# Two-layer decoder with retention heads, pooling, Strassen projections and gated embeddings

A Trainium2 kernel in Tile, and a series of changes to it. Each change is traced through the code, then its result is given.

The kernel runs two decoder layers over 576 token columns, 512 for the prompt and 64 for eight samples. For most matrix products each fp32 operand is split into a high and a low float32r part, and the product is formed from three TensorE passes that accumulate in PSUM; the large projections use Strassen-style block sums. `head` scores the prompt, reads and updates the retention state and normalises, while `pool_group` computes windowed means, and intermediate results go through DRAM tiles such as `m_dram` and `proj_dram`. SBUF tiles come from tagged slots, from the numbered `m` slots, or from `Ring` objects that rotate over those. Tile's dependency tracking orders the engines and DMAs, with a few extra edges from `order` and `after_all`.

## The inputs

The reference program's inputs, by name, type and shape:

~~~text
x_prompt: float32 [1, 512, 2048]
x_sample: float32 [8, 8, 2048]
state_ret: float32 [2, 8, 4, 256, 256]
state_pool: float32 [2, 8, 15, 1024]
p_prompt: float32 [2, 1, 512, 256]
p_sample: float32 [2, 8, 8, 256]
w_in: float32 [2, 2048, 6144]
w_pool: float32 [2, 4, 256, 256]
pool_scale: float32 [2, 1024]
w_out: float32 [2, 2048, 2048]
pre_g: float32 [2, 2048]
post_g: float32 [2, 2048]
w_ple: float32 [2, 256, 2048]
ple_g: float32 [2, 2048]
w_ple_gate: float32 [2, 2048, 2048]
b_ple_gate: float32 [2, 2048]
~~~

## The kernel

This version passes the check below. Parts that the changes do not touch are left out, as marked.

~~~python
from contextlib import ExitStack
import concourse.bass as bass
import concourse.tile as tile
from concourse import mybir
from concourse._compat import with_exitstack
F32 = mybir.dt.float32
F32R = mybir.dt.float32r
I32 = mybir.dt.int32
AF = mybir.ActivationFunctionType
ALU = mybir.AluOpType
PSUM = bass.MemoryType.PSUM
P = 128
L = 2
KT = 16
NP = 512
NB = 8
NS = 8
NT = NP + NB * NS
HN = NT // 2
QN = NT // 4
NH = 4
DK = 256
WINDOWS = (2, 4, 8, 16)
BUF = 15
SEG = BUF + NS
EW = BUF + NP + NB * SEG
EPS = 1e-6
HB = 32
def half(ap, h):
    return ap[:, h * HN:(h + 1) * HN]
@with_exitstack
def decoder_kernel(ctx: ExitStack, tc: tile.TileContext, a, decay8):
    nc = tc.nc
    sb = ctx.enter_context(tc.tile_pool(name="sb", bufs=1))
    ps = ctx.enter_context(tc.tile_pool(name="ps", bufs=2, space=PSUM))
    BUFS = {"raw": 2, "wh": 5, "wl": 5, "S": 3, "long": 4, "tmp": 4, "d": 4, "part": 4, "x": 4, "u": 6, "g": 2, "smp": 2, "es": 2}
    def buf(tag, shape=(P, NT), dt=F32):
        return sb.tile(list(shape), dt, tag=tag, name=tag, bufs=BUFS.get(tag, 1))
    def slot(i, shape=(P, NT), dt=F32):
        return sb.tile(list(shape), dt, tag=f"m{i}", name=f"m{i}", bufs=1)
    class Ring:
        def __init__(self, first, n):
            self.first, self.n, self.i = first, n, 0
        def tile(self, shape=(P, NT), dt=F32):
            t = slot(self.first + self.i, shape, dt)
            self.i = (self.i + 1) % self.n
            return t
    def tmp():
        return buf("tmp")
    def load_const(name, shape):
        t = sb.tile(shape, F32, name="c_" + name)
        nc.sync.dma_start(out=t, in_=a[name])
        return t
    ones = sb.tile([P, 32], F32, name="ones")
    nc.vector.memset(ones, 1.0)
    pick = sb.tile([P, 4, P], F32, name="pick")
# ... lines 57 to 59 left out
    own_rows = sb.tile([P, 4], F32, name="own_rows")
    nc.vector.memset(own_rows, 0.0)
    for r in range(4):
        nc.vector.memset(own_rows[32 * r:32 * r + 32, r:r + 1], 1.0)
    def dram(name, n=KT):
        return [tc.dram_tile([P, NT], F32, name=f"{name}{i}") for i in range(n)]
    x_dram, m_dram = dram("x"), [dram(f"m{l}") for l in range(L)]
    ple_dram = [dram(f"ple{l}") for l in range(L)]
    gate_dram = [dram(f"gate{l}") for l in range(L)]
    operand_dram = [[tc.dram_tile([P, NT], F32R, name=f"operand{l}_{i}") for i in range(28)] for l in range(L)]
    proj_dram = [dram(f"proj{l}", 48) for l in range(L)]
    def split(hi, lo, src, scale=None):
        if scale is None:
            nc.scalar.copy(hi, src)
            return nc.vector.tensor_tensor(out=lo, in0=src, in1=hi.bitcast(F32), op=ALU.subtract)
        else:
            nc.scalar.activation(hi, src, AF.Copy, scale=scale)
            return nc.vector.scalar_tensor_tensor(
                out=lo, in0=src, scalar=scale, in1=hi.bitcast(F32), op0=ALU.mult, op1=ALU.subtract
            )
    last_split = [None]
    def load_weights(src):
        raw = buf("raw", (P, 16, P))
        nc.sync.dma_start(out=raw, in_=src)
        return raw
    def split_part(src):
        hi = buf("wh", (P, 4, P), F32R)
        lo = buf("wl", (P, 4, P), F32R)
        last_split[0] = split(hi, lo, src)
        return hi, lo
    def split_weights(raw, first, n):
        parts = [split_part(raw[:, c:c + 4]) for c in range(first, first + n, 4)]
        return [(parts[k // 4][0][:, k % 4], parts[k // 4][1][:, k % 4]) for k in range(n)]
    def mm3(out, wh, wl, xh, xl, start, stop, **kw):
        nc.tensor.matmul(out, wh, xh, start=start, stop=False, **kw)
        nc.tensor.matmul(out, wh, xl, start=False, stop=False, **kw)
        nc.tensor.matmul(out, wl, xh, start=False, stop=stop, **kw)
    def acc_tile():
        return ps.tile([P, 512], F32, tag="acc", name="acc", bufs=4)
    def mix_tile():
        return ps.tile([P, 512], F32, tag="po", name="po", bufs=2)
    def bank(shape):
        return ps.tile(list(shape), F32, tag="pb", name="pb", bufs=2)
    def gemm(w, xs, new=acc_tile, by_half=False):
        acc = [new()[:, :HN] for _ in range(2)]
        n = len(w)
        for hs in ((0,), (1,)) if by_half else ((0, 1),):
            for i, ((wh, wl), (xh, xl)) in enumerate(zip(w, xs)):
                for passno, (u, v) in enumerate(((wh, xh), (wh, xl), (wl, xh))):
                    for h in hs:
                        nc.tensor.matmul(
                            acc[h], u, v[:, h * HN:(h + 1) * HN],
                            start=(i == 0 and passno == 0), stop=(i == n - 1 and passno == 2),
                        )
        return acc
    def operand_set():
        return {n: [] for n in ("b11", "b12", "t1", "t2", "t3", "t4", "b21", "b22", "src")}
    def order(ops):
        stack = ExitStack()
        for at in ("tail", "tail_act"):
            if at in ops:
                stack.enter_context(tc.issue_after(ops[at].ins))
        return stack
    def own_slots(j):
        return [(lambda dims, i=i: slot(i, dims, F32R)) for i in (j, 4 + 2 * j, 5 + 2 * j, 12 + 2 * j, 13 + 2 * j, 20 + 2 * j, 21 + 2 * j)]
    def early_slots(j):
        return [(lambda dims, i=i: slot(i, dims, F32R)) for i in (j, 16 + 2 * j, 17 + 2 * j, 12 + 2 * j, 13 + 2 * j, 20 + 2 * j, 21 + 2 * j)]
    def spare_slots(j):
        tags = 3 * ["part"] + 2 * ["g"] + ["mask", "long"] if j else ["part"] + 6 * ["u"]
        return [(lambda dims, tag=tag: buf(tag, dims, F32R)) for tag in tags]
    def blocks(xs, pairs=range(4), ops=None, slots=own_slots, plain=None, gain=lambda k: None):
        ops = operand_set() if ops is None else ops
        new, x1 = {}, {}
        for j in pairs:
            new[j] = iter(slots(j))
            with order(ops):
                x1[j] = xs(2 * j)
            o = next(new[j])((P, 2, HN))
            split(o[:, 0], o[:, 1], x1[j][:, :HN], gain(2 * j))
            ops["b11"].append((o[:, 0], o[:, 1]))
            if plain:
                o = buf(plain, (P, 2, HN), F32R)
                split(o[:, 0], o[:, 1], x1[j][:, HN:], gain(2 * j))
                ops["b12"].append((o[:, 0], o[:, 1]))
        for j in pairs:
            with order(ops):
                x2 = xs(2 * j + 1)
            hi, lo = next(new[j])((P, NT)), next(new[j])((P, NT))
            split(hi, lo, x2, gain(2 * j + 1))
            ops["b21"].append((hi[:, :HN], lo[:, :HN]))
            ops["b22"].append((hi[:, HN:], lo[:, HN:]))
            ops["src"].append((x1[j], x2, new[j]))
        return ops
    def block_sums(eng, x1, x2, t12, t34):
        b11, b12 = x1[:, :HN], x1[:, HN:]
        b21, b22 = x2[:, :HN], x2[:, HN:]
        eng.tensor_tensor(out=t12[:, :HN], in0=b12, in1=b11, op=ALU.subtract)
        eng.tensor_tensor(out=t12[:, HN:], in0=b22, in1=t12[:, :HN], op=ALU.subtract)
        eng.tensor_tensor(out=t34[:, :HN], in0=b22, in1=b12, op=ALU.subtract)
        return eng.tensor_tensor(out=t34[:, HN:], in0=b21, in1=t12[:, HN:], op=ALU.subtract)
    def sums_of_blocks(ops, pairs=range(4), tag="u", engines=None, sums=None):
        for j in pairs:
            x1, x2, new = ops["src"][j]
            eng = engines[j] if engines else nc.vector
            if sums:
                t12, t34 = sums(2 * j), sums(2 * j + 1)
            else:
                t12, t34 = (buf(tag) for _ in range(2))
                with order(ops):
                    last = block_sums(eng, x1, x2, t12, t34)
                if eng is nc.vector:
                    ops["tail"] = last
            for src, n1, n2 in ((t12, "t1", "t2"), (t34, "t3", "t4")):
                hi, lo = next(new)((P, NT)), next(new)((P, NT))
                split(hi, lo, src)
                ops[n1].append((hi[:, :HN], lo[:, :HN]))
                ops[n2].append((hi[:, HN:], lo[:, HN:]))
        return ops
    def operands(xs, pairs=range(4), ops=None, tag="u", slots=own_slots):
        ops = operand_set() if ops is None else ops
        for j in pairs:
            blocks(xs, [j], ops, slots)
            sums_of_blocks(ops, [j], tag)
        return ops
    def plain_unit(raw, ops, d0, d1):
        for d, quads in ((d0, (0, 1)), (d1, (2, 3))):
            acc = [acc_tile()[:, :HN] for _ in range(2)]
            for i, quad in enumerate(quads):
                wh, wl = split_part(raw[:, 4 * quad:4 * quad + 4])
                if quad == 1:
                    ops["tail"] = last_split[0]
                for j in range(4):
                    xs = [ops[n][j] for n in (("b11", "b12") if i == 0 else ("b21", "b22"))]
                    for passno in range(3):
                        w = wl if passno == 2 else wh
                        for h in range(2):
                            nc.tensor.matmul(
                                acc[h], w[:, j], xs[h][passno == 1],
                                start=(i == 0 and j == 0 and passno == 0), stop=(i == 1 and j == 3 and passno == 2),
                            )
            for h in range(2):
                ops["tail_act"] = nc.scalar.copy(half(d, h), acc[h])
            yield
    def unit(raw, ops, d0, d1, first, eng):
        a11, a12, a21, a22 = (raw[:, 4 * i:4 * i + 4] for i in range(4))
        def combine(x, y, op, eng):
            s = buf("S", (P, 4, P))
            eng.tensor_tensor(out=s, in0=x, in1=y, op=op)
            return s
        def product(out, w, xs, start):
            wh, wl = split_part(w)
            for j, (xh, xl) in enumerate(xs):
                mm3(out, wh[:, j], wl[:, j], xh, xl, start and j == 0, j == 3, skip_group_check=True)
        def put(dst, src):
            if first:
                ops["tail_act"] = nc.scalar.copy(dst, src)
            else:
                nc.vector.tensor_tensor(out=dst, in0=dst, in1=src, op=ALU.add)
        def add(dst, src):
            return nc.vector.tensor_tensor(out=dst, in0=dst, in1=src, op=ALU.add)
        p, q = acc_tile()[:, :HN], acc_tile()[:, :HN]
# ... lines 221 to 242 left out
    def run_units(units):
        prev = None
        for u in units:
            next(u)
            if prev:
                next(prev, None)
            next(u)
            prev = u
        next(prev, None)
    def token_sums(sums, src, start, stop):
        for q in range(4):
            nc.tensor.matmul(sums[32 * q:32 * q + 32], ones, src[:, q * QN:(q + 1) * QN], start=start, stop=stop)
    def together(sums, srcs, start, stop):
        for i, src in enumerate(srcs):
            for q in range(4):
                mm = nc.tensor.matmul(
                    sums[32 * q:32 * q + 32], ones, src[:, q * QN:(q + 1) * QN],
                    start=start and i == 0, stop=stop and i == len(srcs) - 1,
                )
                if q == i == 0:
                    after_all(mm, [last_square[0]])
    def rsqrt(out, srcs, n, sums=None):
        if sums is None:
            sums = mix_tile()[:, :QN]
            for i, src in enumerate(srcs):
                token_sums(sums, src, i == 0, i == len(srcs) - 1)
        v, t, r = (w[:, i * QN:(i + 1) * QN] for w in (tmp(),) for i in range(3))
        nc.vector.tensor_scalar(v, sums, 1.0 / n, EPS, op0=ALU.mult, op1=ALU.add)
        nc.vector.tensor_scalar(r.bitcast(I32), v.bitcast(I32), 1, None, op0=ALU.logical_shift_right)
        nc.vector.tensor_scalar(r.bitcast(I32), r.bitcast(I32), -1.0, float(0x5F3759DF), op0=ALU.mult, op1=ALU.add)
        for _ in range(3):
            nc.vector.scalar_tensor_tensor(out=t, in0=r, scalar=-0.5, in1=r, op0=ALU.mult, op1=ALU.mult)
            nc.vector.tensor_tensor(out=t, in0=t, in1=v, op=ALU.mult)
            nc.vector.scalar_tensor_tensor(out=r, in0=t, scalar=1.5, in1=r, op0=ALU.add, op1=ALU.mult)
        for h in range(2):
            rows = mix_tile()[:, :HN]
            for q in (2 * h, 2 * h + 1):
                nc.tensor.matmul(rows[:, (q % 2) * QN:(q % 2 + 1) * QN], pick[:, q], r, start=True, stop=True)
            nc.scalar.copy(half(out, h), rows)
    last_square = [None]
    def after_all(ins, others):
        for other in others:
            tc.add_manual_dep(
                ins.ins, other.ins.name, mybir.DependencyInfo(mybir.DependencyClass.Sync, mybir.DependencyReason.DATA),
                reason="one burst",
            )
    def square(out, src):
        if isinstance(src, list):
            for h in range(2):
                last_square[0] = nc.scalar.activation(half(out, h), src[h], AF.Square)
        else:
            nc.scalar.activation(out, src, AF.Square)
    def square_into(acc, src, first):
        if first:
            square(acc, src)
        else:
            sq = tmp()
            square(sq, src)
            nc.vector.tensor_tensor(out=acc, in0=acc, in1=sq, op=ALU.add)
    warm = buf("mask", (P, 2, P))
    nc.gpsimd.memset(warm, 0.0)
    idle = bank((P, P))
    for _ in range(12):
        nc.tensor.matmul(idle, warm[:, 0], warm[:, 1], start=True, stop=True)
    vec = {"pre_g": sb.tile([P, L, KT], F32, name="c_pre_g")}
    nc.scalar.dma_start(out=vec["pre_g"], in_=a["pre_g"])
    consts = {}
    def load_tables():
        for n in ("post_g", "ple_g", "b_gate"):
            vec[n] = load_const(n, [P, L, KT])
        vec["pool_scale"] = load_const("pool_scale", [P, L, 8])
        consts["ident"] = load_const("ident", [P, P])
        consts["kdec"] = load_const("kdec", [P, NH, 4])
        consts["qdec_s"] = load_const("qdec_s", [P, NH, NS])
        consts["kdec_s"] = load_const("kdec_s", [P, NH, NS])
        consts["mask_s"] = load_const("mask_s", [P, NH, 64])
        consts["invcnt"] = load_const("invcnt", [P, 4, 16])
    def retention_state(l, h, s0_ring, qrep, kst, vst, po_s):
        for bg in range(2):
            s0s, loads = [], []
            for r in range(4):
                s0 = buf("x", (P, 2, DK)) if bg else s0_ring.tile((P, 2, DK))
                loads.append(nc.sync.dma_start(out=s0, in_=a["state_ret"][l, 4 * bg + r, h].rearrange("(t p) e -> p t e", p=P)))
                s0s.append(s0)
            for dt in range(2):
                for r in range(4):
                    b = 4 * bg + r
                    mm = nc.tensor.matmul(
                        po_s[32 * r:32 * r + 32, bg], qrep[:, dt, b * 32:b * 32 + 32], s0s[r][:, dt],
                        start=(dt == 0), stop=(dt == 1),
                    )
                    if dt == 0 and r == 0:
                        after_all(mm, loads)
            for r2 in range(2):
                kz = buf("u", (P, 2, DK), F32R)
                for i in range(2):
                    r = 2 * r2 + i
                    nc.scalar.activation(kz[:, i], kst[:, bg].bitcast(F32), AF.Copy, scale=own_rows[:, r:r + 1])
                for i in range(2):
                    r = 2 * r2 + i
                    s0 = s0s[r]
                    sp = bank((P, 2, DK))
                    for dt in range(2):
                        nc.tensor.matmul(sp[:, dt], kz[:, i, dt * P:(dt + 1) * P], vst[:, bg], start=True, stop=True)
                    nc.vector.scalar_tensor_tensor(out=s0, in0=s0, scalar=decay8[h], in1=sp, op0=ALU.mult, op1=ALU.add)
                    nc.sync.dma_start(out=a["new_ret_s"][l, 4 * bg + r, h].rearrange("(t p) e -> p t e", p=P), in_=s0)
# ... lines 349 to 354 left out
    def in_first(l, raws, ops):
        ss = buf("long") if l == 0 else stats["ss"]
        if l == 0:
            x, key = {}, ("in1", pairs[0])
            raws[key] = buf("raw", (P, 16, P))
            for quad, ks in enumerate(((0,), (2, 4, 6), (1,), (3, 5, 7))):
                if quad < 2:
                    cols = slice(4 * quad, 4 * quad + 4)
                    nc.sync.dma_start(out=raws[key][:, cols], in_=a["w_in1"][l, pairs[0], :, cols])
                for k in ks:
                    x[k] = buf("x" if len(x) < 4 else "part")
                    nc.sync.dma_start(out=x[k], in_=a["x"][:, k])
            nc.sync.dma_start(out=raws[key][:, 8:], in_=a["w_in1"][l, pairs[0], :, 8:])
        def gain(k):
            return vec["pre_g"][:, l, k:k + 1]
        FIRST = 8
        r2 = []
        def rest(k):
            if l == 0:
                t = buf("x")
                nc.sync.dma_start(out=t, in_=a["x"][:, k])
                square_into(ss, t, k == 0)
            t = buf("x")
            nc.sync.dma_start(out=t, in_=a["x"][:, k + 8] if l == 0 else x_dram[k + 8])
            if l == 0:
                square_into(ss, t, False)
            hi, lo = (slot(28 + 2 * k + i, (P, NT), F32R) for i in range(2))
            split(hi, lo, t, scale=vec["pre_g"][:, l, k + 8:k + 9])
            r2.append((hi, lo))
        def tables():
            rB = buf("long")
            rsqrt(rB, [ss], KT * P)
            cos, sin = buf("long"), buf("long")
            nc.sync.dma_start(out=cos, in_=a["cos"])
            nc.sync.dma_start(out=sin, in_=a["sin"])
            nc.vector.tensor_tensor(out=cos, in0=cos, in1=rB, op=ALU.mult)
            nc.vector.tensor_tensor(out=sin, in0=sin, in1=rB, op=ALU.mult)
            return r2, rB, cos, sin
        if ops is None:
            ops = blocks(lambda k: x[k], plain="tmp", gain=gain)
        out = []
        n_plain = 2 if l == 0 else 1
        keys = [("in1", p) for p in pairs] + [("in2", p) for p in pairs[:2]]
        def step(i, pr):
            fetch(l, raws, keys[i:i + 2])
            d = buf("d"), buf("d")
            if i < n_plain:
                yield from plain_unit(raws.pop(("in1", pr)), ops, d[0], d[1])
            else:
                if i == n_plain:
                    if l == 0:
                        for k in range(8):
                            nc.vector.tensor_scalar(x[k], x[k], gain(k), None, op0=ALU.mult)
                    sums_of_blocks(ops, range(2 * l, 4), engines=(nc.vector, nc.vector, nc.gpsimd, nc.gpsimd))
                yield from unit(raws.pop(("in1", pr)), ops, d[0], d[1], True, nc.vector if i >= 6 else nc.gpsimd)
            fetch(l, raws, keys[i + 2:i + 3])
            for c in range(2):
                nc.sync.dma_start(out=proj_dram[l][2 * pr + c], in_=d[c])
            if i == 3 and l == 0:
                load_tables()
            with order(ops):
                if FIRST <= i < FIRST + 8:
                    rest(i - FIRST)
                if i == FIRST + 8:
                    out.append(tables())
        run_units(step(i, pr) for i, pr in enumerate(pairs))
        return out[0]
    def fetch(l, raws, keys):
        for key in keys:
            if key not in raws:
                src = {"in1": "w_in1", "in2": "w_in2", "out": "w_out", "gate1": "w_gate1", "gate2": "w_gate2"}[key[0]]
                ap = a[src][l]
                for i in key[1:]:
                    ap = ap[i]
                raws[key] = load_weights(ap)
    def in_phase(l, raws, r2, rB, cos, sin):
# ... lines 431 to 445 left out
        def rotary(pr):
            x = [rot_ring.tile() for _ in range(2)]
            u = [buf("d") for _ in range(2)]
            for i, t in enumerate(columns(pr)):
                nc.vector.tensor_tensor(out=x[i], in0=t, in1=cos, op=ALU.mult)
                nc.vector.tensor_tensor(out=u[i], in0=t, in1=sin, op=ALU.mult)
            nc.vector.tensor_tensor(out=x[0], in0=x[0], in1=u[1], op=ALU.subtract)
            nc.vector.tensor_tensor(out=x[1], in0=x[1], in1=u[0], op=ALU.add)
            return x
        def silu_gates(pr):
            for t in columns(pr):
                g = buf("g")
                nc.vector.tensor_tensor(out=g, in0=t, in1=rB, op=ALU.mult)
                nc.scalar.activation(g, g, AF.Silu)
                yield g
        def split_prompt(x):
            out = []
            for t in x:
                hi, lo = b_ring.tile((P, NP), F32R), b_ring.tile((P, NP), F32R)
                split(hi, lo, t[:, :NP])
                out.append((hi, lo))
            return out
        def by_batch(t):
            return t.rearrange("p d (b t) -> p (d b) t", t=NS)
        def sample_part(x, name, h):
            t = buf("smp", (P, 2, 64))
            for d in range(2):
                nc.vector.tensor_tensor(
                    out=t[:, d].rearrange("p (b t) -> p b t", t=NS), in0=x[d][:, NP:].rearrange("p (b t) -> p b t", t=NS),
                    in1=consts[name][:, h].unsqueeze(1).broadcast_to([P, NB, NS]), op=ALU.mult,
                )
            return t
# ... lines 478 to 494 left out
        def token_major(x, scale=None):
            out = []
            for j2 in range(2):
                tp = bank((P, 2, DK))
                for j in range(2):
                    for dt in range(2):
                        c = (2 * j2 + j) * P
                        nc.tensor.transpose(tp[:, j, dt * P:(dt + 1) * P], x[dt][:, c:c + P], consts["ident"])
                hi, lo = b_ring.tile((P, 2, DK), F32R), b_ring.tile((P, 2, DK), F32R)
                if scale is None:
                    split(hi, lo, tp)
                else:
                    for j in range(2):
                        jj = 2 * j2 + j
                        split(hi[:, j], lo[:, j], tp[:, j], scale=scale[:, jj:jj + 1])
                out += [(hi[:, j], lo[:, j]) for j in range(2)]
            return out
        def head(h):
# ... lines 513 to 526 left out
            v = [rot_ring.tile() for _ in range(2)]
            for i, t in enumerate(columns(16 + h)):
                nc.vector.tensor_tensor(out=v[i], in0=t, in1=rB, op=ALU.mult)
            vt = token_major(v)
            vc = buf("smp", (P, 2, 64))
            for e in range(2):
                nc.scalar.copy(vc[:, e], v[e][:, NP:])
            vst = sample_rows(vc, (0, 1))
            tp = bank((P, 512))
            for dt in range(2):
                nc.tensor.transpose(tp[:, dt * P:(dt + 1) * P], v[dt][:, NT - P:], ident)
            vs = buf("vs", (P, DK))
            nc.scalar.copy(vs, tp[:, :DK])
            po = [mix_tile() for _ in range(2)]
            for j in range(4):
                c0 = min(j, 2) * P
                n = NP - c0
                sp = bank((P, 512))
                for dt in range(2):
                    mm3(sp[:, :n], ks[dt][0][:, j * P:(j + 1) * P], ks[dt][1][:, j * P:(j + 1) * P],
                        qs[dt][0][:, c0:], qs[dt][1][:, c0:], dt == 0, dt == 1)
                m0 = c0 - j * P + P
                sm = tmp()
                nc.vector.tensor_tensor(out=sm[:, :n], in0=sp[:, :n], in1=mask[:, m0:m0 + n], op=ALU.mult)
                sth, stl = st_ring.tile((P, NP), F32R), st_ring.tile((P, NP), F32R)
                split(sth[:, :n], stl[:, :n], sm[:, :n])
                for e in range(2):
                    mm3(po[e][:, c0:], vt[j][0][:, e * P:(e + 1) * P], vt[j][1][:, e * P:(e + 1) * P],
                        sth[:, :n], stl[:, :n], j == 0, j == 3)
            o = [rot_ring.tile() for _ in range(2)]
            for e in range(2):
                nc.scalar.copy(o[e][:, :NP], po[e])
            pss = bank((P, 512))
            for dt in range(2):
                nc.tensor.matmul(pss[:, :64], k[dt][:, NT - P:], q[dt][:, NP:], start=(dt == 0), stop=(dt == 1))
            sts = buf("sts", (P, 64))
            nc.vector.tensor_tensor(out=sts, in0=pss[:, :64], in1=consts["mask_s"][:, h], op=ALU.mult)
            pot = bank((P, 2, 64))
            for e in range(2):
                nc.tensor.matmul(pot[:, e], vs[:, e * P:(e + 1) * P], sts, start=True, stop=True)
            for e in range(2):
                nc.scalar.copy(o[e][:, NP:], pot[:, e])
# ... lines 569 to 573 left out
            for e in range(2):
                for bg in range(2):
                    nc.tensor.transpose(pot[:, e, bg], osb[:, bg, e * P:(e + 1) * P], ident)
            for e in range(2):
                os = o[e][:, NP:].rearrange("p (b t) -> p b t", t=NS)
                new = pot[:, e].rearrange("p g (b r t) -> p (g b) r t", r=4, t=NS)[:, :, 0]
                nc.vector.tensor_tensor(out=os, in0=os, in1=new, op=ALU.add)
            sq, sq2 = tmp(), tmp()
            nc.scalar.activation(sq, o[0], AF.Square)
            nc.scalar.activation(sq2, o[1], AF.Square)
            ro = tmp()
            rsqrt(ro, [sq, sq2], DK)
            for e in range(2):
                nc.vector.tensor_tensor(out=o[e], in0=o[e], in1=ro, op=ALU.mult)
            kt = token_major(k, scale=consts["kdec"][:, h])
            sf = bank((P, 2, DK))
            for dt in range(2):
                for j in range(4):
                    mm3(sf[:, dt], kt[j][0][:, dt * P:(dt + 1) * P], kt[j][1][:, dt * P:(dt + 1) * P],
                        vt[j][0], vt[j][1], j == 0, j == 3)
            so = s0_ring.tile((P, 2, DK))
            nc.scalar.copy(so, sf)
            nc.sync.dma_start(out=a["new_ret_p"][l, h].rearrange("(t p) e -> p t e", p=P), in_=so)
            for i, g in enumerate(silu_gates(20 + h)):
                nc.vector.tensor_tensor(out=o[i], in0=o[i], in1=g, op=ALU.mult)
            sums = [tmp() for _ in range(2)]
            block_sums(nc.vector, *o, *sums)
            both = buf("x", (P, 2, HN), F32R)
            split(both[:, 0], both[:, 1], o[0][:, :HN])
            nc.gpsimd.dma_start(out=operand_dram[l][7 * h], in_=both.rearrange("p a n -> p (a n)"))
            for i, src in enumerate([o[1]] + sums):
                parts = [buf("x", (P, NT), F32R) for _ in range(2)]
                split(*parts, src)
                for k, part in enumerate(parts):
                    nc.gpsimd.dma_start(out=operand_dram[l][7 * h + 1 + 2 * i + k], in_=part)
        def load_operands(j, ops):
            new = own_slots(j)
            tiles = []
            for i in range(7):
                t = new[i]((P, NT))
                nc.gpsimd.dma_start(out=t, in_=operand_dram[l][7 * j + i])
                tiles.append(t)
            ops["b11"].append((tiles[0][:, :HN], tiles[0][:, HN:]))
            for i, names in enumerate((("b21", "b22"), ("t1", "t2"), ("t3", "t4"))):
                hi, lo = tiles[1 + 2 * i:3 + 2 * i]
                for h, name in enumerate(names):
                    ops[name].append((half(hi, h), half(lo, h)))
        def pool_group(g):
            w = WINDOWS[g]
            npool = buf("np", (P, 2, 9, BUF))
            wraw = buf("u", (P, 2, DK))
            nc.sync.dma_start(out=wraw, in_=a["w_pool"][l, g])
            es = buf("u", (P, 2, 16 + NB * SEG))
            nc.vector.memset(es[:, :, :16], 0.0)
            nc.sync.dma_start(out=es[:, :, 16:], in_=a["state_pool"][l, :, 2 * g:2 * g + 2])
            wh, wl = buf("u", (P, 2, DK), F32R), buf("u", (P, 2, DK), F32R)
            split(wh, wl, wraw)
            xs = []
            for i, t in enumerate(columns(g)):
                e = buf("d", (P, 16 + NP))
                nc.vector.memset(e[:, :16], 0.0)
                nc.vector.tensor_tensor(out=e[:, 16:], in0=t[:, :NP], in1=rB[:, :NP], op=ALU.mult)
                seg = es[:, i, 16:].rearrange("p (b s) -> p b s", s=SEG)
                nc.vector.tensor_tensor(
                    out=seg[:, :, BUF:], in0=t[:, NP:].rearrange("p (b s) -> p b s", s=NS),
                    in1=rB[:, NP:].rearrange("p (b s) -> p b s", s=NS), op=ALU.mult,
                )
                nc.scalar.copy(npool[:, i, 0], e[:, NP + 1:])
                nc.scalar.copy(npool[:, i, 1:], seg[:, :, NS:])
                s, ss = tmp(), buf("es", (P, NB, SEG))
                for out, src, n in ((s[:, :NP], e, NP), (ss.rearrange("p b s -> p (b s)"), es[:, i], NB * SEG)):
                    nc.vector.tensor_tensor_scan(out, src[:, 16:], src[:, 16 - w:16 - w + n], 0.0, ALU.add, ALU.subtract)
                p = tmp()
                nc.vector.tensor_tensor(out=p[:, :16], in0=s[:, :16], in1=consts["invcnt"][:, g], op=ALU.mult)
                nc.vector.tensor_tensor(out=p[:, :16], in0=p[:, :16], in1=e[:, 16:32], op=ALU.subtract)
                nc.vector.scalar_tensor_tensor(
                    out=p[:, 16:NP], in0=s[:, 16:NP], scalar=1.0 / w, in1=e[:, 32:], op0=ALU.mult, op1=ALU.subtract
                )
                nc.vector.scalar_tensor_tensor(
                    out=p[:, NP:].rearrange("p (b s) -> p b s", s=NS), in0=ss[:, :, BUF:], scalar=1.0 / w,
                    in1=seg[:, :, BUF:], op0=ALU.mult, op1=ALU.subtract,
                )
                hi, lo = buf("u", (P, NT), F32R), buf("u", (P, NT), F32R)
                split(hi, lo, p)
                xs.append((hi, lo))
            nc.sync.dma_start(out=a["new_pool"][l, :, 2 * g:2 * g + 2], in_=npool)
            for c, gate in enumerate(silu_gates(4 + g)):
                acc = gemm([(wh[:, i, c * P:(c + 1) * P], wl[:, i, c * P:(c + 1) * P]) for i in range(2)], xs, mix_tile)
                kt = 2 * g + c
                y = buf("d")
                for i in range(2):
                    nc.vector.scalar_tensor_tensor(
                        out=half(y, i), in0=acc[i], scalar=vec["pool_scale"][:, l, kt:kt + 1], in1=half(gate, i),
                        op0=ALU.mult, op1=ALU.mult,
                    )
                nc.sync.dma_start(out=m_dram[l][kt], in_=y)
        for h in range(NH):
            head(h)
        out_ops = operand_set()
        for j, g in enumerate(groups):
            pool_group(g)
            load_operands(j, out_ops)
        return out_ops
    def loader(tiles):
        def xs(k):
            t = buf("x")
            nc.sync.dma_start(out=t, in_=tiles[k])
            return t
        return xs
    def out_phase(l, raws, ops_out):
        mo = [None] * KT
        ssm = buf("long")
        keys = [("out", g, p) for g in range(2) for p in range(8)]
# ... lines 687 to 710 left out
        for k in range(2):
            t = buf("x")
            nc.sync.dma_start(out=t, in_=a["p"][l, :, k])
            hi, lo = buf("d", (P, NT), F32R), buf("d", (P, NT), F32R)
            split(hi, lo, t)
            pp.append((hi, lo))
        sums = mix_tile()[:, :QN]
        squares = []
        for c8 in range(2):
            raw = load_weights(a["w_ple"][l, :, c8 * 8:(c8 + 1) * 8].rearrange("p c k n -> p (c k) n"))
            w = split_weights(raw, 0, 16)
            for c in range(8):
                ct = c8 * 8 + c
                acc = gemm(w[2 * c:2 * c + 2], pp)
                t, sq = buf("part"), buf(("tmp", "tmp", "tmp", "tmp", "g", "g", "u", "u")[ct % 8])
                for i in range(2):
                    nc.scalar.copy(half(t, i), acc[i])
                nc.gpsimd.dma_start(out=ple_dram[l][ct], in_=t)
                last_square[0] = nc.scalar.activation(sq, t, AF.Square)
                squares.append(sq)
                if len(squares) == 4:
                    together(sums, squares, ct == 3, ct == KT - 1)
                    squares = []
        def residual(first):
            def xs(k):
                kt = first + k
                m = mo[kt]
                xr = buf("x")
                nc.sync.dma_start(out=xr, in_=a["x"][:, kt] if l == 0 else x_dram[kt])
                nc.vector.scalar_tensor_tensor(
                    out=m, in0=m, scalar=vec["post_g"][:, l, kt:kt + 1], in1=rM, op0=ALU.mult, op1=ALU.mult
                )
                nc.vector.tensor_tensor(out=m, in0=m, in1=xr, op=ALU.add)
                return m
            return xs
        if l < L - 1:
            stats["ss"] = buf("long")
        rP = buf("long")
        def load_embedding(ct):
            pl = buf("x")
            nc.sync.dma_start(out=pl, in_=ple_dram[l][ct])
            return pl
        def gated(ct, t, acc, by_half):
            if ct + 2 < KT:
                pls.append(load_embedding(ct + 2))
            pl = pls[ct]
            nc.vector.scalar_tensor_tensor(
                out=pl, in0=pl, scalar=vec["ple_g"][:, l, ct:ct + 1], in1=rP, op0=ALU.mult, op1=ALU.mult
            )
            for hs in ((0,), (1,)) if by_half else ((0, 1),):
                cols = slice(hs[0] * HN, (hs[-1] + 1) * HN)
                for h in hs:
                    nc.vector.tensor_tensor(out=half(t, h), in0=acc[h], in1=half(t, h), op=ALU.add)
                gate, pc, mc = t[:, cols], pl[:, cols], mo[ct][:, cols]
                nc.scalar.activation(gate, gate, AF.Sigmoid, bias=vec["b_gate"][:, l, ct:ct + 1])
                nc.vector.tensor_tensor(out=pc, in0=pc, in1=gate, op=ALU.mult)
                nc.vector.tensor_tensor(out=mc, in0=mc, in1=pc, op=ALU.add)
                if l == L - 1:
                    nc.sync.dma_start(out=a["y"][:, ct, cols], in_=mc)
            if l < L - 1:
                nc.sync.dma_start(out=x_dram[ct], in_=mo[ct])
                square_into(stats["ss"], mo[ct], ct == 0)
# ... lines 773 to 775 left out
        def fetch_gate(n, m):
            for i in range(n, min(m, len(keys))):
                fetch(l if i < 16 else l + 1, raws, keys[i:i + 1])
        gate_ops = blocks(residual(0), plain="u")
        def gate_step(p):
# ... lines 781 to 793 left out
            if p < 4:
                hi, lo = (buf("u" if p < 3 else "g", (P, NT), F32R) for _ in range(2))
            else:
                hi, lo = (slot(m, (P, NT), F32R) for m in ((16, 17), (18, 19), (24, 25), (26, 27))[p - 4])
            with order(gate_ops):
                split(hi, lo, x2(p))
            g2.append((hi, lo))
        x2, g2 = residual(8), []
        run_units(gate_step(p) for p in range(8))
        def next_xs(k):
            nc.scalar.activation(mo[k], mo[k], AF.Copy, scale=vec["pre_g"][:, l + 1, k:k + 1])
            return mo[k]
        next_ops = operand_set() if l < L - 1 else None
        pls = [load_embedding(ct) for ct in range(2)]
        for p in range(8):
            raw = raws.pop(("gate2", p))
            for c in range(2):
                ct = 2 * p + c
                t = buf("part")
                nc.sync.dma_start(out=t, in_=gate_dram[l][ct])
                w = split_weights(raw, 8 * c, 8)
                if c == 1:
                    fetch_gate(p + 9, p + 11)
                by_half = l == L - 1 and ct == KT - 1
                gated(ct, t, gemm(w, g2, by_half=by_half), by_half)
            if l < L - 1 and p >= 4:
                blocks(next_xs, [p - 4], next_ops, plain="d")
# ... lines 821 to 830 left out
def _tables(np):
    f = np.float32
    half = DK // 2
    inv = (10000.0 ** (-(np.arange(half, dtype=f) / f(half))).astype(np.float64)).astype(f)
    pos = np.concatenate([np.arange(NP), 4096 + np.tile(np.arange(NS), NB)]).astype(f)
    ang = (inv[:, None] * pos[None, :]).astype(np.float64)
    lg = np.log(f(1.0) - f(2.0) ** (f(-5.0) - np.arange(NH, dtype=f))).astype(np.float64)
    sc = DK ** -0.5
    p = np.arange(P)
    d = (np.arange(640) - P)[None, :] - p[:, None]
    mask = np.where(d[:, None] >= 0, np.exp(np.maximum(d, 0)[:, None] * lg[None, :, None]) * sc, 0.0)
    tok = np.arange(64)
    t, b = tok % NS, tok // NS
    ds = t[None, :] - t[:, None]
    ok = (b[None, :] == b[:, None]) & (ds >= 0)
    mask_s = np.where(ok[:, None], np.exp(np.maximum(ds, 0)[:, None] * lg[None, :, None]) * sc, 0.0)
    kdec = np.exp((NP - 1 - (p[:, None, None] + P * np.arange(4)[None, None, :])) * lg[None, :, None]) * sc
    ones = np.ones((P, 1, 1))
    qdec_s = ones * np.exp((t[:NS] + 1)[None, :] * lg[:, None])[None]
    kdec_s = ones * (np.exp((NS - 1 - t[:NS])[None, :] * lg[:, None]) * sc)[None]
    w = np.array(WINDOWS)
    invcnt = ones * (1.0 / np.minimum(np.arange(16)[None, :] + 1, w[:, None]))[None]
    tables = {
        "cos": np.cos(ang), "sin": np.sin(ang), "ident": np.eye(P),
# ... lines 855 to 858 left out
def kernel(x_prompt, x_sample, state_ret, state_pool, p_prompt, p_sample, w_in, w_pool, pool_scale, w_out,
# ... lines 860 to 862 left out
    from concourse.bass_utils import run_bass_kernel_spmd
    def cols(w):
        l, k, c = w.shape
        return np.asarray(w).reshape(l, k // P, P, c // P, P).transpose(0, 3, 2, 1, 4)
    def strassen(w):
        l, k, c = w.shape
        w = np.asarray(w).reshape(l, k // (8 * P), 4, 2, P, c // (2 * P), 2, P)
        return w.transpose(0, 1, 5, 4, 6, 3, 2, 7).reshape(l, k // (8 * P), c // (2 * P), P, 16, P)
    def second_half(w):
        l, k, c = w.shape
        w = np.asarray(w).reshape(l, 2, 8, P, c // (2 * P), 2, P)[:, 1]
        return w.transpose(0, 3, 2, 4, 1, 5).reshape(l, c // (2 * P), P, 16, P)
    def per_channel(v):
        return np.asarray(v).reshape(L, -1, P).transpose(2, 0, 1)
# ... lines 877 to 899 left out
    aps = {k: nc.dram_tensor("in_" + k, v.shape, mybir.dt.from_np(v.dtype), kind="ExternalInput").ap() for k, v in arrays.items()}
    aps.update({k: nc.dram_tensor("out_" + k, s, F32, kind="ExternalOutput").ap() for k, s in outs.items()})
# ... lines 902 to 915 left out
~~~

## The check

Each version is built for the chip and then run in the instruction-level simulator with its race detector on. The run must end, and the outputs must be finite and agree with the reference within bounds. A version can fail by a data race (a PSUM bank conflict among them), a semaphore race, a deadlock, NaN or inf, wrong values, a read of memory that it has not written, or a refusal by the build. The simulator fills memory that was never written with NaN and refuses most reads of bytes that still belong to an earlier tile. Tile gives a tile its slot at its first write; tiles of one tag take their slots in the order in which the code first writes them, while other ready work may be reordered; a deadlock over slots is found when the kernel is built.

## Change 1, to the kernel above

~~~diff
--- before.py
+++ after.py
@@ -66,7 +66,7 @@
     x_dram, m_dram = dram("x"), [dram(f"m{l}") for l in range(L)]
     ple_dram = [dram(f"ple{l}") for l in range(L)]
     gate_dram = [dram(f"gate{l}") for l in range(L)]
-    operand_dram = [[tc.dram_tile([P, NT], F32R, name=f"operand{l}_{i}") for i in range(28)] for l in range(L)]
+    sums_dram = [dram(f"sums{l}", 8) for l in range(L)]
     proj_dram = [dram(f"proj{l}", 48) for l in range(L)]
     def split(hi, lo, src, scale=None):
         if scale is None:
@@ -175,11 +175,11 @@
                 ops[n1].append((hi[:, :HN], lo[:, :HN]))
                 ops[n2].append((hi[:, HN:], lo[:, HN:]))
         return ops
-    def operands(xs, pairs=range(4), ops=None, tag="u", slots=own_slots):
+    def operands(xs, pairs=range(4), ops=None, tag="u", slots=own_slots, sums=None):
         ops = operand_set() if ops is None else ops
         for j in pairs:
             blocks(xs, [j], ops, slots)
-            sums_of_blocks(ops, [j], tag)
+            sums_of_blocks(ops, [j], tag, sums=sums)
         return ops
     def plain_unit(raw, ops, d0, d1):
         for d, quads in ((d0, (0, 1)), (d1, (2, 3))):
@@ -321,7 +321,7 @@
         for bg in range(2):
             s0s, loads = [], []
             for r in range(4):
-                s0 = buf("x", (P, 2, DK)) if bg else s0_ring.tile((P, 2, DK))
+                s0 = s0_ring.tile((P, 2, DK))
                 loads.append(nc.sync.dma_start(out=s0, in_=a["state_ret"][l, 4 * bg + r, h].rearrange("(t p) e -> p t e", p=P)))
                 s0s.append(s0)
             for dt in range(2):
@@ -596,28 +596,11 @@
             nc.sync.dma_start(out=a["new_ret_p"][l, h].rearrange("(t p) e -> p t e", p=P), in_=so)
             for i, g in enumerate(silu_gates(20 + h)):
                 nc.vector.tensor_tensor(out=o[i], in0=o[i], in1=g, op=ALU.mult)
-            sums = [tmp() for _ in range(2)]
+                nc.sync.dma_start(out=m_dram[l][8 + 2 * h + i], in_=o[i])
+            sums = [buf("x") for _ in range(2)]
             block_sums(nc.vector, *o, *sums)
-            both = buf("x", (P, 2, HN), F32R)
-            split(both[:, 0], both[:, 1], o[0][:, :HN])
-            nc.gpsimd.dma_start(out=operand_dram[l][7 * h], in_=both.rearrange("p a n -> p (a n)"))
-            for i, src in enumerate([o[1]] + sums):
-                parts = [buf("x", (P, NT), F32R) for _ in range(2)]
-                split(*parts, src)
-                for k, part in enumerate(parts):
-                    nc.gpsimd.dma_start(out=operand_dram[l][7 * h + 1 + 2 * i + k], in_=part)
-        def load_operands(j, ops):
-            new = own_slots(j)
-            tiles = []
-            for i in range(7):
-                t = new[i]((P, NT))
-                nc.gpsimd.dma_start(out=t, in_=operand_dram[l][7 * j + i])
-                tiles.append(t)
-            ops["b11"].append((tiles[0][:, :HN], tiles[0][:, HN:]))
-            for i, names in enumerate((("b21", "b22"), ("t1", "t2"), ("t3", "t4"))):
-                hi, lo = tiles[1 + 2 * i:3 + 2 * i]
-                for h, name in enumerate(names):
-                    ops[name].append((half(hi, h), half(lo, h)))
+            for i, t in enumerate(sums):
+                nc.sync.dma_start(out=sums_dram[l][2 * h + i], in_=t)
         def pool_group(g):
             w = WINDOWS[g]
             npool = buf("np", (P, 2, 9, BUF))
@@ -672,7 +655,7 @@
         out_ops = operand_set()
         for j, g in enumerate(groups):
             pool_group(g)
-            load_operands(j, out_ops)
+            operands(loader(m_dram[l][8:]), [j], out_ops, sums=loader(sums_dram[l]))
         return out_ops
     def loader(tiles):
         def xs(k):
@@ -723,10 +706,10 @@
                 ct = c8 * 8 + c
                 acc = gemm(w[2 * c:2 * c + 2], pp)
                 t, sq = buf("part"), buf(("tmp", "tmp", "tmp", "tmp", "g", "g", "u", "u")[ct % 8])
+                square(sq, acc)
                 for i in range(2):
                     nc.scalar.copy(half(t, i), acc[i])
-                nc.gpsimd.dma_start(out=ple_dram[l][ct], in_=t)
-                last_square[0] = nc.scalar.activation(sq, t, AF.Square)
+                nc.sync.dma_start(out=ple_dram[l][ct], in_=t)
                 squares.append(sq)
                 if len(squares) == 4:
                     together(sums, squares, ct == 3, ct == KT - 1)
@@ -746,14 +729,9 @@
         if l < L - 1:
             stats["ss"] = buf("long")
         rP = buf("long")
-        def load_embedding(ct):
+        def gated(ct, t, acc, by_half):
             pl = buf("x")
             nc.sync.dma_start(out=pl, in_=ple_dram[l][ct])
-            return pl
-        def gated(ct, t, acc, by_half):
-            if ct + 2 < KT:
-                pls.append(load_embedding(ct + 2))
-            pl = pls[ct]
             nc.vector.scalar_tensor_tensor(
                 out=pl, in0=pl, scalar=vec["ple_g"][:, l, ct:ct + 1], in1=rP, op0=ALU.mult, op1=ALU.mult
             )
@@ -804,7 +782,6 @@
             nc.scalar.activation(mo[k], mo[k], AF.Copy, scale=vec["pre_g"][:, l + 1, k:k + 1])
             return mo[k]
         next_ops = operand_set() if l < L - 1 else None
-        pls = [load_embedding(ct) for ct in range(2)]
         for p in range(8):
             raw = raws.pop(("gate2", p))
             for c in range(2):
~~~

The heads' results now go to `m_dram` and `sums_dram` unsplit and are split on reload, all `s0` tiles come from `s0_ring`, and `ple_dram` tiles load inside `gated`. Two things are to be checked: whether `s0_ring` can serve both `bg` groups with four `s0` tiles live at once, and whether `operands` gets pair `j`'s tiles in the order and "x" slots that `blocks` and `sums_of_blocks` need.

`retention_state` takes four tiles per `bg`, and `after_all(mm, loads)` needs all four loaded before the first `po_s` matmul. The kernel already kept four alive in the ring for `bg` 0, so it has at least four slots. A tile is free once `scalar_tensor_tensor` has updated it and its store to `new_ret_s` has read it. No step of `bg` 0 needs anything from `bg` 1, so the second group waits for slots of earlier ring tiles and cannot block the first.

`m_dram[l][8 + 2 * h + i]` receives `o[i]`; the pool groups use entries 0 to 7. `sums_dram[l][2 * h]` and the next entry receive `t12` and `t34`. For pair `j`, `blocks` loads 8 + 2j for `b11` and 9 + 2j for `b21` and `b22`, then `sums(2 * j)` gives `t1`, `t2` and `sums(2 * j + 1)` gives `t3`, `t4`. These are the names `load_operands` filled, and `ops["src"][j]` is the entry just appended.

That is four "x" tiles in four slots, each read only by its own `split`. Tile orders every DRAM tile's store before its load, including `ple_dram` inside `gated`.

Verdict: it passes the check.

Result: the version passed the check.

## Change 2, to the kernel above

~~~diff
--- before.py
+++ after.py
@@ -135,17 +135,17 @@
             with order(ops):
                 x1[j] = xs(2 * j)
             o = next(new[j])((P, 2, HN))
-            split(o[:, 0], o[:, 1], x1[j][:, :HN], gain(2 * j))
+            split(o[:, 0], o[:, 1], x1[j][:, :HN])
             ops["b11"].append((o[:, 0], o[:, 1]))
             if plain:
                 o = buf(plain, (P, 2, HN), F32R)
-                split(o[:, 0], o[:, 1], x1[j][:, HN:], gain(2 * j))
+                split(o[:, 0], o[:, 1], x1[j][:, HN:])
                 ops["b12"].append((o[:, 0], o[:, 1]))
         for j in pairs:
             with order(ops):
                 x2 = xs(2 * j + 1)
             hi, lo = next(new[j])((P, NT)), next(new[j])((P, NT))
-            split(hi, lo, x2, gain(2 * j + 1))
+            split(hi, lo, x2)
             ops["b21"].append((hi[:, :HN], lo[:, :HN]))
             ops["b22"].append((hi[:, HN:], lo[:, HN:]))
             ops["src"].append((x1[j], x2, new[j]))
~~~

The splits in `blocks` no longer pass `gain`, so `b11`, `b12`, `b21` and `b22` are made from the values that `xs` returns. Two things are to be checked: whether layer 0's block operands carry the same `pre_g` scaling as `t1` to `t4` and `r2`, and whether the calls that build `gate_ops` and `next_ops` get all the scaling they need from `xs` alone.

At layer 0, `in_first` fills `x[k]` by DMA from `a["x"][:, k]` and calls `blocks(lambda k: x[k], plain="tmp", gain=gain)`. The lambda applies no factor; the `gain` argument of the splits was the only place where `pre_g` entered `b11`, `b12`, `b21` and `b22`. The in-place `tensor_scalar(x[k], x[k], gain(k), ...)` comes at `i == n_plain`, step 2, after those splits in the code, so they read raw input.

`sums_of_blocks` follows that scaling, so `t1` to `t4` carry `pre_g`, and `rest` splits channel tiles 8 to 15 with `scale=vec["pre_g"]`. `plain_unit` therefore sums unscaled products at steps 0 and 1, and each layer 0 `unit` of `in_first` combines raw blocks with scaled sums. `rB` is one factor per token and cannot restore a factor per channel. The tiles stored to `proj_dram[0]` are wrong if `pre_g` differs from one in channel tiles 0 to 7.

`gate_ops` passes no `gain`, and `residual` does all its scaling. `next_xs` multiplies by `pre_g` itself. Those two calls are unaffected; layer 0 corrupts everything after it.

Verdict: it gives wrong values.

Result: the version gave wrong values.

~~~text
output 0 (1, 512, 2048): relative error 2.901e-02 (under 2e-2 is asked for); farthest at (0, 407, 1819): -25.76685333251953 for -8.628528594970703
output 1 (8, 8, 2048): relative error 3.394e-02 (under 2e-2 is asked for); farthest at (2, 3, 1731): -6.958944320678711 for -18.18878936767578
output 2 (2, 1, 4, 256, 256): relative error 2.920e-02 (under 2e-2 is asked for); farthest at (1, 0, 3, 229, 231): 0.025761907920241356 for -0.08558811992406845
output 3 (2, 1, 15, 1024): relative error 2.230e-02 (under 2e-2 is asked for); farthest at (1, 0, 10, 241): 1.121556043624878 for 1.002584457397461
output 4 (2, 8, 4, 256, 256): relative error 1.083e-02 (under 2e-2 is asked for); farthest at (1, 7, 1, 34, 158): -0.34034284949302673 for -0.30235904455184937
[cut]
~~~

## Change 3, to the kernel above

~~~diff
--- before.py
+++ after.py
@@ -538,21 +538,45 @@
             vs = buf("vs", (P, DK))
             nc.scalar.copy(vs, tp[:, :DK])
             po = [mix_tile() for _ in range(2)]
+            n = 2 * P
             for j in range(4):
-                c0 = min(j, 2) * P
-                n = NP - c0
+                c0 = j // 2 * n
+                cols = slice(c0, c0 + n)
                 sp = bank((P, 512))
                 for dt in range(2):
                     mm3(sp[:, :n], ks[dt][0][:, j * P:(j + 1) * P], ks[dt][1][:, j * P:(j + 1) * P],
-                        qs[dt][0][:, c0:], qs[dt][1][:, c0:], dt == 0, dt == 1)
+                        qs[dt][0][:, cols], qs[dt][1][:, cols], dt == 0, dt == 1)
                 m0 = c0 - j * P + P
                 sm = tmp()
                 nc.vector.tensor_tensor(out=sm[:, :n], in0=sp[:, :n], in1=mask[:, m0:m0 + n], op=ALU.mult)
                 sth, stl = st_ring.tile((P, NP), F32R), st_ring.tile((P, NP), F32R)
                 split(sth[:, :n], stl[:, :n], sm[:, :n])
                 for e in range(2):
-                    mm3(po[e][:, c0:], vt[j][0][:, e * P:(e + 1) * P], vt[j][1][:, e * P:(e + 1) * P],
-                        sth[:, :n], stl[:, :n], j == 0, j == 3)
+                    mm3(po[e][:, cols], vt[j][0][:, e * P:(e + 1) * P], vt[j][1][:, e * P:(e + 1) * P],
+                        sth[:, :n], stl[:, :n], j % 2 == 0, j == 1, skip_group_check=True)
+            kt = token_major(k, scale=consts["kdec"][:, h])
+            def state_of(js):
+                sf = bank((P, 2, DK))
+                for dt in range(2):
+                    for j in js:
+                        mm3(sf[:, dt], kt[j][0][:, dt * P:(dt + 1) * P], kt[j][1][:, dt * P:(dt + 1) * P],
+                            vt[j][0], vt[j][1], j == js[0], j == js[-1])
+                return sf
+            so = s0_ring.tile((P, 2, DK))
+            nc.scalar.copy(so, state_of((0, 1)))
+            s1h, s1l = (st_ring.tile((P, 2, DK), F32R) for _ in range(2))
+            split(s1h, s1l, so)
+            qb = []
+            for dt in range(2):
+                t = tmp()[:, :n]
+                nc.vector.tensor_tensor(out=t, in0=q[dt][:, n:NP], in1=mask[:, 3 * P:], op=ALU.mult)
+                both = st_ring.tile((P, 2, n), F32R)
+                split(both[:, 0], both[:, 1], t)
+                qb.append((both[:, 0], both[:, 1]))
+            for e in range(2):
+                for dt in range(2):
+                    mm3(po[e][:, n:], s1h[:, dt, e * P:(e + 1) * P], s1l[:, dt, e * P:(e + 1) * P], *qb[dt],
+                        False, dt == 1, skip_group_check=True)
             o = [rot_ring.tile() for _ in range(2)]
             for e in range(2):
                 nc.scalar.copy(o[e][:, :NP], po[e])
@@ -585,15 +609,6 @@
             rsqrt(ro, [sq, sq2], DK)
             for e in range(2):
                 nc.vector.tensor_tensor(out=o[e], in0=o[e], in1=ro, op=ALU.mult)
-            kt = token_major(k, scale=consts["kdec"][:, h])
-            sf = bank((P, 2, DK))
-            for dt in range(2):
-                for j in range(4):
-                    mm3(sf[:, dt], kt[j][0][:, dt * P:(dt + 1) * P], kt[j][1][:, dt * P:(dt + 1) * P],
-                        vt[j][0], vt[j][1], j == 0, j == 3)
-            so = s0_ring.tile((P, 2, DK))
-            nc.scalar.copy(so, sf)
-            nc.sync.dma_start(out=a["new_ret_p"][l, h].rearrange("(t p) e -> p t e", p=P), in_=so)
             for i, g in enumerate(silu_gates(20 + h)):
                 nc.vector.tensor_tensor(out=o[i], in0=o[i], in1=g, op=ALU.mult)
             sums = [tmp() for _ in range(2)]
@@ -839,6 +854,7 @@
     p = np.arange(P)
     d = (np.arange(640) - P)[None, :] - p[:, None]
     mask = np.where(d[:, None] >= 0, np.exp(np.maximum(d, 0)[:, None] * lg[None, :, None]) * sc, 0.0)
+    mask[:, :, 3 * P:] = np.exp((np.arange(2 * P, NP) - (NP - 1))[None, None, :] * lg[None, :, None])
     tok = np.arange(64)
     t, b = tok % NS, tok // NS
     ds = t[None, :] - t[:, None]
~~~

The prompt part of `head` now works in two 256-column halves joined by a carried state in `so`, and the later block with `sf` and the `new_ret_p` DMA is taken out. Two things are to be checked: whether `po[e][:, n:]` holds both its own blocks' sums and the carried-state products, and whether `a["new_ret_p"]` receives the state of all four key blocks for every head.

For each `e`, `j` 0 and 1 write columns 0 to 255 of `po[e]`, and `j` 2 and 3 write columns 256 to 511. `j % 2 == 0` starts a group at `j` 0 and at `j` 2. The Trainium skill, page "PSUM — Partial Sum Buffer", says a starting matmul clears its bank's written bits but no data, so the finished first half survives. `j` 3 and both `dt` passes over `s1h` and `s1l` do not start, so they add onto what `j` 2 wrote. `kdec` decays key s by 511 − s and the new mask columns give t − 511, which together make t − s. The second half is complete.

`so` is written once, from `state_of((0, 1))`, and read by `split(s1h, s1l, so)`. No line calls `state_of((2, 3))`, so key blocks 2 and 3 never reach a state.

The removed block also held the only printed DMA into `a["new_ret_p"]`. Even the partial `so` is not stored, so that missing sum cannot show: for every layer and head the output stays unwritten memory, which the simulator filled with NaN.

Verdict: it produces NaN or inf.

Result: the version produced NaN or inf.

~~~text
output 0 (1, 512, 2048): relative error 2.789e-06 (under 2e-2 is asked for); farthest at (0, 377, 1061): -33.156986236572266 for -33.15834426879883
output 1 (8, 8, 2048): relative error 2.738e-06 (under 2e-2 is asked for); farthest at (4, 5, 1997): 20.587604522705078 for 20.588531494140625
output 2 (2, 1, 4, 256, 256): relative error nan (under 2e-2 is asked for); farthest at (0, 0, 0, 0, 0): nan for -0.14215737581253052; 524288 of 524288 elements are not finite
output 3 (2, 1, 15, 1024): relative error 1.651e-06 (under 2e-2 is asked for); farthest at (1, 0, 1, 38): 2.686244487762451 for 2.6862354278564453
output 4 (2, 8, 4, 256, 256): relative error 7.883e-07 (under 2e-2 is asked for); farthest at (1, 1, 1, 9, 122): -0.2540128231048584 for -0.25401610136032104
[cut]
~~~

## Change 4, to the kernel above

~~~diff
--- before.py
+++ after.py
@@ -538,21 +538,47 @@
             vs = buf("vs", (P, DK))
             nc.scalar.copy(vs, tp[:, :DK])
             po = [mix_tile() for _ in range(2)]
+            n = 2 * P
             for j in range(4):
-                c0 = min(j, 2) * P
-                n = NP - c0
+                c0 = j // 2 * n
+                cols = slice(c0, c0 + n)
                 sp = bank((P, 512))
                 for dt in range(2):
                     mm3(sp[:, :n], ks[dt][0][:, j * P:(j + 1) * P], ks[dt][1][:, j * P:(j + 1) * P],
-                        qs[dt][0][:, c0:], qs[dt][1][:, c0:], dt == 0, dt == 1)
+                        qs[dt][0][:, cols], qs[dt][1][:, cols], dt == 0, dt == 1)
                 m0 = c0 - j * P + P
                 sm = tmp()
                 nc.vector.tensor_tensor(out=sm[:, :n], in0=sp[:, :n], in1=mask[:, m0:m0 + n], op=ALU.mult)
                 sth, stl = st_ring.tile((P, NP), F32R), st_ring.tile((P, NP), F32R)
                 split(sth[:, :n], stl[:, :n], sm[:, :n])
                 for e in range(2):
-                    mm3(po[e][:, c0:], vt[j][0][:, e * P:(e + 1) * P], vt[j][1][:, e * P:(e + 1) * P],
-                        sth[:, :n], stl[:, :n], j == 0, j == 3)
+                    mm3(po[e][:, cols], vt[j][0][:, e * P:(e + 1) * P], vt[j][1][:, e * P:(e + 1) * P],
+                        sth[:, :n], stl[:, :n], j % 2 == 0, j == 1, skip_group_check=True)
+            kt = token_major(k, scale=consts["kdec"][:, h])
+            def state_of(js):
+                sf = bank((P, 2, DK))
+                for dt in range(2):
+                    for j in js:
+                        mm3(sf[:, dt], kt[j][0][:, dt * P:(dt + 1) * P], kt[j][1][:, dt * P:(dt + 1) * P],
+                            vt[j][0], vt[j][1], j == js[0], j == js[-1])
+                return sf
+            so = s0_ring.tile((P, 2, DK))
+            nc.scalar.copy(so, state_of((0, 1)))
+            s1h, s1l = (st_ring.tile((P, 2, DK), F32R) for _ in range(2))
+            split(s1h, s1l, so)
+            qb = []
+            for dt in range(2):
+                t = tmp()[:, :n]
+                nc.vector.tensor_tensor(out=t, in0=q[dt][:, n:NP], in1=mask[:, 3 * P:], op=ALU.mult)
+                both = st_ring.tile((P, 2, n), F32R)
+                split(both[:, 0], both[:, 1], t)
+                qb.append((both[:, 0], both[:, 1]))
+            for e in range(2):
+                for dt in range(2):
+                    mm3(po[e][:, n:], s1h[:, dt, e * P:(e + 1) * P], s1l[:, dt, e * P:(e + 1) * P], *qb[dt],
+                        False, dt == 1, skip_group_check=True)
+            nc.vector.tensor_tensor(out=so, in0=so, in1=state_of((2, 3)), op=ALU.add)
+            nc.sync.dma_start(out=a["new_ret_p"][l, h].rearrange("(t p) e -> p t e", p=P), in_=so)
             o = [rot_ring.tile() for _ in range(2)]
             for e in range(2):
                 nc.scalar.copy(o[e][:, :NP], po[e])
@@ -585,15 +611,6 @@
             rsqrt(ro, [sq, sq2], DK)
             for e in range(2):
                 nc.vector.tensor_tensor(out=o[e], in0=o[e], in1=ro, op=ALU.mult)
-            kt = token_major(k, scale=consts["kdec"][:, h])
-            sf = bank((P, 2, DK))
-            for dt in range(2):
-                for j in range(4):
-                    mm3(sf[:, dt], kt[j][0][:, dt * P:(dt + 1) * P], kt[j][1][:, dt * P:(dt + 1) * P],
-                        vt[j][0], vt[j][1], j == 0, j == 3)
-            so = s0_ring.tile((P, 2, DK))
-            nc.scalar.copy(so, sf)
-            nc.sync.dma_start(out=a["new_ret_p"][l, h].rearrange("(t p) e -> p t e", p=P), in_=so)
             for i, g in enumerate(silu_gates(20 + h)):
                 nc.vector.tensor_tensor(out=o[i], in0=o[i], in1=g, op=ALU.mult)
             sums = [tmp() for _ in range(2)]
@@ -722,15 +739,12 @@
             for c in range(8):
                 ct = c8 * 8 + c
                 acc = gemm(w[2 * c:2 * c + 2], pp)
-                t, sq = buf("part"), buf(("tmp", "tmp", "tmp", "tmp", "g", "g", "u", "u")[ct % 8])
+                t, sq = buf("part"), buf("u")
+                square(sq, acc)
                 for i in range(2):
                     nc.scalar.copy(half(t, i), acc[i])
-                nc.gpsimd.dma_start(out=ple_dram[l][ct], in_=t)
-                last_square[0] = nc.scalar.activation(sq, t, AF.Square)
-                squares.append(sq)
-                if len(squares) == 4:
-                    together(sums, squares, ct == 3, ct == KT - 1)
-                    squares = []
+                token_sums(sums, sq, ct == 0, ct == KT - 1)
+                nc.sync.dma_start(out=ple_dram[l][ct], in_=t)
         def residual(first):
             def xs(k):
                 kt = first + k
@@ -746,14 +760,9 @@
         if l < L - 1:
             stats["ss"] = buf("long")
         rP = buf("long")
-        def load_embedding(ct):
+        def gated(ct, t, acc, by_half):
             pl = buf("x")
             nc.sync.dma_start(out=pl, in_=ple_dram[l][ct])
-            return pl
-        def gated(ct, t, acc, by_half):
-            if ct + 2 < KT:
-                pls.append(load_embedding(ct + 2))
-            pl = pls[ct]
             nc.vector.scalar_tensor_tensor(
                 out=pl, in0=pl, scalar=vec["ple_g"][:, l, ct:ct + 1], in1=rP, op0=ALU.mult, op1=ALU.mult
             )
@@ -804,7 +813,6 @@
             nc.scalar.activation(mo[k], mo[k], AF.Copy, scale=vec["pre_g"][:, l + 1, k:k + 1])
             return mo[k]
         next_ops = operand_set() if l < L - 1 else None
-        pls = [load_embedding(ct) for ct in range(2)]
         for p in range(8):
             raw = raws.pop(("gate2", p))
             for c in range(2):
~~~

The prompt part of `head` works in two halves joined by a carried state, and the embedding phase squares from `acc`, sums each `sq` at once and loads `pl` inside `gated`. Two things are to be checked: whether `po[e][:, n:]` combines its own scores and the carried state with matching decay, and whether `sums` takes each `sq` exactly once while its "u" slot holds it.

The carried part multiplies `q[dt][:, n:NP]` by `mask[:, 3 * P:]`, columns 384 to 639. `_tables` fills column c of row p from `d`, which is c − 128 − p, so query 256 + i is scaled by exp((256 + i − p)·lg)·sc, with p a feature row of `q`. `s1h` and `s1l` hold keys scaled by `kdec` to exp((511 − s)·lg)·sc. To reach exp((t − s)·lg)·sc at t = 256 + i, the factor on `q` must be exp((i − 255)·lg).

For head 0, lg is log(31/32). At i = 0 about 3,280 is needed, and row 0 supplies (31/32)^256 / 16, about 0.000018. The scores of `j` 2 and 3 use mask columns below 384 and are right, but `po[e][:, n:]` loses nearly all contribution of keys 0 to 255. Prompt tokens 256 to 511 come out wrong, and layer 1 builds its prompt state from them.

`token_sums` runs once per `ct`, with `start` at 0 and `stop` at 15, and its four matmuls read each quarter of `sq` once. Each "u" slot, one of six, is held until those reads, so `sums` is correct.

Verdict: it gives wrong values.

Result: the version gave wrong values.

~~~text
output 0 (1, 512, 2048): relative error 4.812e-02 (under 2e-2 is asked for); farthest at (0, 259, 600): 33.03327178955078 for -1.1796064376831055
output 1 (8, 8, 2048): relative error 2.737e-06 (under 2e-2 is asked for); farthest at (4, 5, 1997): 20.587703704833984 for 20.588531494140625
output 2 (2, 1, 4, 256, 256): relative error 2.848e-02 (under 2e-2 is asked for); farthest at (1, 0, 3, 27, 234): 0.1101013571023941 for 0.25162404775619507
output 3 (2, 1, 15, 1024): relative error 1.204e-02 (under 2e-2 is asked for); farthest at (1, 0, 2, 902): 0.9400150775909424 for 1.0105971097946167
output 4 (2, 8, 4, 256, 256): relative error 7.888e-07 (under 2e-2 is asked for); farthest at (1, 1, 1, 9, 122): -0.2540128231048584 for -0.25401610136032104
[cut]
~~~
